# A change to a kernel

A Trainium2 kernel in raw Bass. Each change is traced through the code before it is run; then its result is given, and at the end why.

## The inputs

From the reference program:

~~~python
D_MODEL = 1024
BATCH = 1
SEQ = 1024
DEPTH = 1
N_MEM = 256
EPS = 1e-5
NEG_INF = -1e30
H_A = 8
HD_A = 64
D_A = H_A * HD_A
WIN_DIL = ((128, 1), (512, 4), (2048, 16))
BLK = 128
D_B = D_MODEL - D_A
S5_CH = 16
S5_G = D_B // S5_CH
S5_P = 64
D_IN = 3 * D_A + D_B
NUM_BUCKETS = 32
REL_MAX_DIST = 2048
H_X = 4
HD_X = 128
D_X = H_X * HD_X
N_EXPERTS = 32
TOP_K = 4
D_FF = D_MODEL
SWIGLU_ALPHA = 1.702
SWIGLU_LIMIT = 7.0
MOE_BLOCK = 128
kernel_name = "hybrid_dilated_s5_moe_trunk"
_drawn_inputs = setup_inputs
def setup_inputs(seed: int = 0) -> dict:
    key = jax.random.key(seed)
    ks = iter(jax.random.split(key, 40))
    def nrm(shape, scale):
        return scale * jax.random.normal(next(ks), shape, jnp.float32)
    def gain(shape):
        return 1.0 + nrm(shape, 0.01)
    L = DEPTH
    n_idx = jnp.arange(S5_P, dtype=jnp.float32)
    return {
        "x": nrm((BATCH, SEQ, D_MODEL), 1.0),
        "mem": nrm((BATCH, N_MEM, D_MODEL), 1.0),
        "rel_bias": nrm((NUM_BUCKETS, H_A), 0.2),
        "norm_mix": gain((L, D_MODEL)),
        "w_in": nrm((L, D_MODEL, D_IN), D_MODEL ** -0.5),
        "s5_a_re": -0.5 + nrm((L, S5_G, S5_P), 0.01),
        "s5_a_im": math.pi * n_idx + nrm((L, S5_G, S5_P), 0.01),
        "s5_b_re": nrm((L, S5_G, S5_P, S5_CH), (2 * S5_CH) ** -0.5),
        "s5_b_im": nrm((L, S5_G, S5_P, S5_CH), (2 * S5_CH) ** -0.5),
        "s5_c_re": nrm((L, S5_G, S5_CH, S5_P), (2 * S5_P) ** -0.5),
        "s5_c_im": nrm((L, S5_G, S5_CH, S5_P), (2 * S5_P) ** -0.5),
        "s5_log_dt": jax.random.uniform(next(ks), (L, S5_G), jnp.float32,
                                        math.log(1e-3), math.log(1e-1)),
        "s5_d": nrm((L, D_B), 1.0),
        "w_glu": nrm((L, D_B, D_B), D_B ** -0.5),
        "b_glu": nrm((L, D_B), 0.01),
        "g_out_attn": gain((L, D_A)),
        "g_out_ssm": gain((L, D_B)),
        "w_out": nrm((L, D_MODEL, D_MODEL), D_MODEL ** -0.5),
        "norm_xattn": gain((L, D_MODEL)),
        "norm_mem": gain((L, D_MODEL)),
        "w_xq": nrm((L, D_MODEL, D_X), D_MODEL ** -0.5),
        "w_xkv": nrm((L, D_MODEL, 2 * D_X), D_MODEL ** -0.5),
        "w_xo": nrm((L, D_X, D_MODEL), D_X ** -0.5),
        "norm_moe": gain((L, D_MODEL)),
        "w_router": nrm((L, D_MODEL, N_EXPERTS), D_MODEL ** -0.5),
        "b_router": nrm((L, N_EXPERTS), 0.01),
        "w1": nrm((L, N_EXPERTS, D_MODEL, 2 * D_FF), D_MODEL ** -0.5),
        "b1": nrm((L, N_EXPERTS, 2 * D_FF), 0.01),
        "w2": nrm((L, N_EXPERTS, D_FF, D_MODEL), D_FF ** -0.5),
        "b2": nrm((L, N_EXPERTS, D_MODEL), 0.01),
        "norm_final": gain((D_MODEL,)),
    }
def setup_inputs(seed=0):
    import zlib
    import numpy as np
    out = dict(_drawn_inputs(seed))
    spreads = {}
    factors = {'s5_a_re': 64.0,
     'b_glu': 5.786,
     'g_out_attn': 3.736,
     'g_out_ssm': 3.739,
     'norm_xattn': 8.0,
     'norm_mem': 8.0,
     'b1': 64.0,
     'b2': 64.0,
     'norm_final': 30.762,
     'norm_moe': 8.0,
     'b_router': 8.0}
    for name, (base, spread) in spreads.items():
        noise = np.random.default_rng([zlib.crc32(name.encode()), seed]).standard_normal(out[name].shape)
        drawn = base * np.exp(spread * noise) if base else spread * noise
        out[name] = __import__('jax').numpy.asarray(drawn.astype(out[name].dtype))
    for name, factor in factors.items():
        out[name] = (out[name] * factor).astype(out[name].dtype)
    return out
~~~

## The kernel

This version passes the check below. Parts that the changes do not touch are left out, as marked.

~~~python
import math
from collections import namedtuple
from contextlib import ExitStack
import numpy as np
import concourse.bass as bass
from concourse import mybir
F32 = mybir.dt.float32
I32 = mybir.dt.int32
U32 = mybir.dt.uint32
ACT = mybir.ActivationFunctionType
ALU = mybir.AluOpType
AX = mybir.AxisListType
P = 128
D = 1024
S = 1024
NB = S // P
KC = D // P
# ... lines 18 to 20 left out
D_A = H_A * HD_A
WIN_DIL = ((128, 1), (512, 4), (2048, 16))
NUM_BUCKETS, REL_MAX = 32, 2048
D_B = D - D_A
MB = D_B // P
CH = 16
G = D_B // CH
ST = 64
T = 8
J = S // T
N_MEM, H_X, HD_X = 256, 4, 128
E, TOPK, F = 32, 4, 1024
LIMIT, ALPHA = 7.0, 1.702
LINE = 1152
WIN = 256
# ... lines 36 to 38 left out
L1S, SLOTS = 8, 12
# ... lines 40 to 43 left out
def shape_constants():
# ... lines 45 to 51 left out
    held = sum(((dist % d == 0) & (dist >= 0) & (dist <= w)).astype(np.float64) for w, d in WIN_DIL)
# ... lines 53 to 56 left out
class Chain:
    def __init__(self, eng, sem):
        self.eng, self.sem, self.n = eng, sem, 0
    def step(self, ins):
        self.n += 1
        ins.then_inc(self.sem, 1)
        return self.n
    def link(self, ins):
        self.eng.wait_ge(self.sem, self.step(ins))
def memory(nc, ctx):
    m = {}
    def at(name, kib, shape, dt=F32):
# ... lines 69 to 190 left out
    at("idx_s", 172, [P, WIN], I32)
    at("gate_l", 173, [P, WIN])
    at("list_t", 176, [P, 2, WIN])
    at("outT", 182, [P, KC, WIN])
    at("orow0", 190, [P, D])
    at("orow1", 194, [P, D])
    at("glu", 198, [P, 2, 2, WIN])
    at("lin", 202, [P, 2, 2, WIN])
    at("fin", 0, [P, NB, D])
    at("fout", 80, [P, NB, D])
# ... lines 201 to 206 stand in the diff
def root(nc, m, ch, col, width, n=1):
    cols = slice(col, col + n)
    ch.link(nc.gpsimd.tensor_scalar(m.ss[:, cols], m.ss[:, cols], width * EPS, None, ALU.add))
    ch.link(nc.gpsimd.tensor_tensor(m.rs[:, cols], m.ss[:, cols], m.half[:, 0:1].to_broadcast([P, n]), ALU.pow))
# ... lines 211 to 217 stand in the diff
    u_out, lam_ok, lam_act, s5_step, act_step, prep_ok = (sem(n) for n in ("u_out", "lam_ok", "lam_act", "s5_step", "act_step", "prep_ok"))
    lam_inv = sem("lam_inv")
    units = [(a.w_in, slice(3 * D_A, 4 * D_A)), (a.w_in, slice(D_A, 2 * D_A)), (a.w_in, slice(2 * D_A, 3 * D_A)),
             (a.w_in, slice(0, D_A)), (a.w_xkv, slice(0, 512)), (a.w_xkv, slice(512, 1024))]
    PRM, CRE, B1G, B2G, MEMG = 16, 17, 19, 20, 21
    @block.sync
    def _(sp):
# ... lines 225 to 233 stand in the diff
            sp.wait_ge(grouped, 8 * (n - 1))
            sp.dma_start((m.wa0 if n % 2 == 0 else m.wa1)[:], chunked(*units[n])).then_inc(w_in[n], 16)
# ... lines 236 to 255 left out
    def proj_dst(i):
        bank = m.ps[:, 4 + i % 4, :]
        if i < 8:
            c, half = divmod(i, 2)
            dst = m.uT[:, c, :].rearrange("p (s j) -> p j s", s=T)[:, half * (J // 2):(half + 1) * (J // 2), :]
# ... lines 261 to 269 left out
        if i < 36:
            return m.kmT[:, i - 32, :], m.ps[:, 4 + i % 4, 0:N_MEM], 1.0
# ... lines 272 to 294 stand in the diff
                act.wait_ge(squared, b)
            nc.scalar.activation(m.junk[:], m.xrow[:, b], ACT.Square, accum_out=m.ss[:, b:b + 1]).then_inc(squared, 1)
        def evac_tr(j):
            act.wait_ge(transposed, j + 1)
            dst, src, g = tr_evac(j, None)
            nc.scalar.activation(dst, src, ACT.Copy if g is None else ACT.Identity, **({} if g is None else {"scale": g})).then_inc(tr_act, 1)
        def evac_pj(i):
            act.wait_ge(grouped, i + 1)
            if i == 24:
# ... lines 304 to 310 stand in the diff
                act.wait_ge(par_in, 48)
                nc.scalar.activation(m.lam[:, 2, 1:2], m.lam[:, 2, 0:1], ACT.Exp).then_inc(lam_act, 1)
            if j == 8:
                act.wait_ge(lam_ok, 1)
                nc.scalar.activation(m.lam[:, 5, :], m.lam[:, 3, :], ACT.Exp).then_inc(lam_act, 1)
# ... lines 316 to 325 stand in the diff
            nc.scalar.activation(m.junk[:], m.memrow[:, b], ACT.Square, accum_out=m.ss[:, NB + b:NB + b + 1]).then_inc(squared, 1)
        for j in range(22, 29, 2):
            evac_tr(j)
        for i in range(32, 38, 2):
            evac_pj(i)
    @block.vector
    def _(dve):
# ... lines 333 to 335 left out
        def evac_tr(j):
            dve.wait_ge(transposed, j + 1)
            dst, src, g = tr_evac(j, None)
            if g is None:
                nc.vector.tensor_copy(dst, src).then_inc(tr_dve, 1)
            else:
                nc.vector.tensor_scalar(dst, src, g, None, ALU.mult).then_inc(tr_dve, 1)
        def evac_pj(i):
            dve.wait_ge(grouped, i + 1)
            if i == 25:
                dve.wait_ge(u_out, 16)
            dst, src, s = proj_dst(i)
# ... lines 348 to 354 stand in the diff
        for j in range(9, 16, 2):
# ... lines 356 to 365 stand in the diff
            evac_tr(j)
        for i in range(33, 38, 2):
            evac_pj(i)
    @block.tensor
    def _(pe):
# ... lines 371 to 374 left out
        def put(j, sources, width=P):
            free_bank(j)
            for i, src in enumerate(sources):
                rows = src.shape[0]
                last = nc.tensor.transpose(m.ps[:, j % 4, i * width:i * width + rows], src, m.ident[0:rows, 0:rows])
            last.then_inc(transposed, 1)
        for half in range(2):
# ... lines 382 to 395 stand in the diff
            if i >= 4:
                pe.wait_ge(pj_act if i % 2 == 0 else pj_dve, (i - 4) // 2 + 1)
            for k in range(KC):
# ... lines 399 to 404 stand in the diff
            w = m.wa0 if n % 2 == 0 else m.wa1
            pe.wait_ge(w_in[n], 16)
            if n == 2:
                for b in range(NB):
# ... lines 409 to 414 stand in the diff
        pe.wait_ge(scaled, NB + 2)
        for k in range(KC):
            put(MEMG + k, [m.memrow[:, b, k * P:(k + 1) * P] for b in range(2)])
        pe.wait_ge(tr_act, 15)
        pe.wait_ge(tr_dve, 14)
        pe.wait_ge(w_in[4], 16)
        for c in range(H_X):
            project(lambda k: m.wa0[:, k, c * P:(c + 1) * P], lambda k: m.memT[:, k, :], N_MEM)
        pe.wait_ge(w_in[5], 16)
# ... lines 424 to 426 left out
    def _(pool):
# ... lines 428 to 432 left out
        ch = Chain(pool, s5_step)
        ch.link(nc.gpsimd.memset(m.half[:], -0.5))
        for b in range(NB):
            pool.wait_ge(squared, b + 1)
            root(nc, m, ch, b, D).then_inc(rooted, 1)
        lam = m.lam
# ... lines 439 to 443 left out
        pool.sem_inc(lam_ok, 1)
# ... lines 445 to 451 left out
        src = lam[:, 4, :]
        for c in (c1, c2, c3):
            ch.link(ts(lam[:, 11, :], lam[:, 10, :], c, None, ALU.mult))
            ch.link(tt(lam[:, 6, :], src, lam[:, 11, :], ALU.subtract))
            src = lam[:, 6, :]
# ... lines 457 to 462 left out
        pool.sem_inc(lam_ok, 1)
# ... lines 464 to 470 left out
        pool.sem_inc(lam_ok, 1)
# ... lines 472 to 480 left out
        for dst, s in ((8, 14), (9, 14), (10, 15), (11, 15), (13, 12)):
            ch.link(nc.gpsimd.tensor_copy(lam[:, dst, :], lam[:, s, :]))
        for dst, s in ((14, 5), (15, 5)):
            ch.link(nc.gpsimd.tensor_copy(lam[:, dst, :], lam[:, s, :]))
        pool.sem_inc(prep_ok, 1)
        pool.wait_ge(tr_act, PRM // 2 + 1)
# ... lines 487 to 501 left out
        for dst, half, part, sign in ((F12[up, 0], up, 0, 1.0), (F12[dn, 0], dn, 1, -1.0), (F12[up, 1], up, 1, -1.0),
                                      (F12[dn, 1], dn, 0, -1.0)):
            ch.link(ts(dst, Pw[half, :, part, :], sign, None, ALU.mult))
        for dst, half, part, sign in ((G12[up, 0], up, 0, 1.0), (G12[dn, 0], dn, 1, 1.0), (G12[up, 1], up, 1, -1.0),
                                      (G12[dn, 1], dn, 0, 1.0)):
            ch.link(ts(dst, Pw[half, 0:T, part, :], sign, None, ALU.mult))
        ch.link(nc.gpsimd.tensor_copy(m.a8[:, 0, :], Pw[:, T, 0, :]))
        for dst, half, sign in ((m.a8[up, 1], up, 1.0), (m.a8[dn, 1], dn, -1.0), (m.a8[up, 2], up, -1.0), (m.a8[dn, 2], dn, 1.0)):
# ... lines 510 to 514 left out
        pool.wait_ge(b_in, 64)
# ... lines 516 to 527 left out
        pool.wait_ge(tr_dve, (CRE + 1) // 2)
        pool.wait_ge(tr_act, (CRE + 1) // 2 + 1)
# ... lines 530 to 534 left out
        for b in range(NB, NB + N_MEM // P):
            pool.wait_ge(squared, b + 1)
            root(nc, m, ch, b, D).then_inc(rooted, 1)
def phase_b(nc, block, m, a, sem):
# ... lines 539 to 543 left out
    def copied(eng, i):
        eng.wait_ge(b_dve if evac_by[i] == "dve" else b_act, evac_by[:i + 1].count(evac_by[i]))
    @block.sync
    def _(sp):
        sp.wait_ge(line_ok, 3)
        sp.dma_start(a.line_dram, m.line[:]).then_inc(line_out, 16)
        for s in range(T):
            sp.dma_start(m.U[s * CH:(s + 1) * CH], a.u_dram[:, s * J:(s + 1) * J].rearrange("(g c) j -> c g j", c=CH)).then_inc(U_in, 16)
# ... lines 552 to 558 left out
        for s in range(T):
            sp.dma_start(m.M1[s * CH:(s + 1) * CH], a.kp_dram[:, :, 112 - CH * s:240 - CH * s]).then_inc(m1_in, 16)
        sp.wait_ge(skewed, 16 * H_A)
    def evac(eng, engine, i):
# ... lines 563 to 566 left out
        if i < B0:
            copy(m.Krow[:, 4 * i:4 * i + 4, :], bank[0:CH]).then_inc(done, 1)
        elif i < V0:
            g = 4 * (i - B0)
            copy(m.Bm[:, g:g + 4, 0:P], bank)
            copy(m.Bm[:, g:g + 4, P:P + ST], bank[:, :, 0:ST]).then_inc(done, 1)
# ... lines 573 to 598 left out
    def _(dve):
# ... lines 600 to 602 left out
        dve.wait_ge(U_in, 16 * T)
# ... lines 604 to 607 left out
    def _(pe):
# ... lines 609 to 626 left out
        pe.wait_ge(U_in, 16 * T)
# ... lines 628 to 633 left out
        pe.wait_ge(m1_in, 16 * T)
# ... lines 635 to 642 left out
def phase_c(nc, block, m, a, sem):
    bias_in = [sem(f"bias_in{h}") for h in range(H_A)]
    scored, maxed, exped, probs_t, probs_copied, valued, normed, c_step, scan_step = (
        sem(n) for n in ("scored", "maxed", "exped", "probs_t", "probs_copied", "valued", "normed", "c_step", "scan_step"))
# ... lines 647 to 649 left out
    before = [sum(halves[:i]) for i in range(N + 1)]
    @block.sync
    def _(sp):
        for h in range(H_A):
            src = bass.AP(a.skew_dram.tensor, h * P * (LINE + 1) + P - 1, [[LINE, P], [1, S]])
# ... lines 655 to 700 left out
        ch = Chain(dve, c_step)
# ... lines 702 to 725 left out
    def _(act):
        for i, (h, q) in enumerate(tiles):
# ... lines 728 to 733 left out
            nc.scalar.activation(m.pr[:, i % 2, 0:keys], m.sc[:, i % 2, 0:keys], ACT.Exp, bias=m.neg[:, i % 8:i % 8 + 1], scale=-1.0,
                                 accum_out=m.den[:, i % 8:i % 8 + 1]).then_inc(exped, 1)
# ... lines 736 to 758 left out
def phase_d(nc, block, m, a, sem):
    wglu_in, wout_in, h_in, yg_out, y_in = sem("wglu_in"), [sem("wout_in0"), sem("wout_in1")], sem("h_in"), sem("yg_out"), sem("y_in")
    wxq_in, wxo_in = sem("wxq_in"), sem("wxo_in")
    filled, d_act, d_dve = sem("filled"), sem("d_act"), sem("d_dve")
    gelued, sq_a, sq_b, sq_h, rooted_d, step_pool, step_dve, step_act = (
        sem(n) for n in ("gelued", "sq_a", "sq_b", "sq_h", "rooted_d", "step_pool", "step_dve", "step_act"))
    gated, scaled_b, h_ready, xn_ready, maxed_x, exped_x, px_ready, y_added = (
        sem(n) for n in ("gated", "scaled_b", "h_ready", "xn_ready", "maxed_x", "exped_x", "px_ready", "y_added"))
    groups, at = [], {}
    def plan(name, count, by):
        at[name] = len(groups)
# ... lines 770 to 788 left out
    def copied(eng, i):
        eng.wait_ge(d_dve if groups[i] == "dve" else d_act, groups[:i + 1].count(groups[i]))
# ... lines 791 to 812 left out
    def _(sp):
# ... lines 814 to 818 left out
        for t in range(T):
            sp.dma_start(a.y_dram[:, :, t, :].rearrange("g c j -> c g j"), m.yg[t * CH:(t + 1) * CH]).then_inc(yg_out, 16)
        sp.wait_ge(yg_out, 16 * T)
        sp.dma_start(m.yT[:], a.y_dram.rearrange("(m g) c t j -> (g c) m t j", m=MB)).then_inc(y_in, 16)
        sp.wait_ge(filled, at["SS"])
        sp.dma_start(m.wd0[:], chunked(a.w_xq, slice(0, 512))).then_inc(wxq_in, 16)
        sp.wait_ge(filled, at["HT"])
# ... lines 826 to 828 left out
    def _(pe):
        count = [0]
        def group(emit):
# ... lines 832 to 834 left out
            emit(bank(i)).then_inc(filled, 1)
# ... lines 836 to 884 left out
        for half in range(2):
            pe.wait_ge(xn_ready, 4 * (half + 1))
# ... lines 887 to 917 left out
    def _(dve):
        ch = Chain(dve, step_dve)
        for q in range(8):
            n = at["Y"] + q
            dve.wait_ge(filled, n + 1)
# ... lines 923 to 926 left out
        def add_to_h(name, i, col):
            b, n = divmod(i, 2)
            dve.wait_ge(filled, at[name] + i + 1)
# ... lines 930 to 935 left out
        dve.wait_ge(rooted_d, 1)
# ... lines 937 to 939 left out
        for i in range(8):
            c, half = divmod(i, 2)
            copied(dve, at["GL"] + i)
            dst = m.ybT[:, c, :].rearrange("p (j t) -> p t j", t=T)[:, 4 * half:4 * half + 4, :]
# ... lines 944 to 946 left out
        for c in range(MB):
            dve.wait_ge(sq_b, c + 1)
            nc.vector.tensor_scalar(m.ybT[:, c, :], m.ybT[:, c, :], m.g_ob[:, c:c + 1], None, ALU.mult).then_inc(scaled_b, 1)
        dve.wait_ge(filled, at["SS"] + 1)
        nc.vector.tensor_copy(m.ss[:, 18:26], bank(at["SS"])[:, 0:NB]).then_inc(d_dve, 1)
        dve.wait_ge(rooted_d, 2)
        copied(dve, at["PA"] + 15)
        def norm(b):
            dve.wait_ge(rooted_d, 3 + b)
            dst = (m.xn, m.xnb)[b // 4][:, b % 4, :]
            nc.vector.tensor_scalar(dst, m.h[:, b], m.rs[:, b:b + 1], None, ALU.mult).then_inc(xn_ready, 1)
# ... lines 958 to 968 left out
        def softmax_front(blk):
            for n in range(4):
                g = at[("S", blk)] + n
                dve.wait_ge(filled, g + 1)
# ... lines 973 to 985 left out
        for blk in range(8):
# ... lines 987 to 990 left out
            dve.wait_ge(filled, g + 1)
# ... lines 992 to 995 left out
            dve.wait_ge(filled, at[("O", blk)] + 1)
# ... lines 997 to 1001 left out
    def _(act):
        ch = Chain(act, step_act)
# ... lines 1004 to 1011 left out
        act.sem_inc(sq_a, 1)
        copied(act, at["YA"] + 7)
        for i in range(8):
            c, half = divmod(i, 2)
            act.wait_ge(filled, at["GL"] + i + 1)
            nc.scalar.activation(m.gate_s[:, c, half * 512:(half + 1) * 512], bank(at["GL"] + i), ACT.Sigmoid,
                                 bias=m.bglu[:, c:c + 1]).then_inc(d_act, 1)
        for c in range(MB):
            act.wait_ge(gated, 2 * (c + 1))
            nc.scalar.activation(m.sq[:, c, :], m.ybT[:, c, :], ACT.Square).then_inc(sq_b, 1)
        for b in range(NB):
            copied(act, at["PB"] + 2 * b + 1)
            ch.link(nc.scalar.activation(m.junkd[:], m.h[:, b], ACT.Square, accum_out=m.ss[:, b:b + 1]))
            act.sem_inc(sq_h, 1)
# ... lines 1026 to 1029 left out
        def exps(blk):
            for n in range(4):
# ... lines 1032 to 1035 left out
                ch.link(nc.scalar.activation(m.px[:, i % 8, :], bank(at[("S", blk)] + n)[:, 0:N_MEM], ACT.Exp, scale=scale_x,
                                             bias=m.negx[:, i % 8:i % 8 + 1], accum_out=m.denx[:, i % 8:i % 8 + 1]))
                act.sem_inc(exped_x, 1)
                act.sem_inc(d_act, 1)
        exps(0)
        for blk in range(8):
            if blk + 1 < 8:
                exps(blk + 1)
            g = at[("T", blk)]
            act.wait_ge(filled, g + 1)
# ... lines 1046 to 1051 stand in the diff
        pool.wait_ge(sq_a, 1)
        root(nc, m, ch, 10, D_A, NB).then_inc(rooted_d, 1)
        copied(pool, at["SS"])
        root(nc, m, ch, 18, D_B, NB).then_inc(rooted_d, 1)
# ... lines 1056 to 1064 stand in the diff
    PAIRS = NB * TOPK
    def copied(eng, i):
        if i < HT + 16:
            eng.wait_ge(e_act if i % 2 == 0 else e_dve, i // 2 + 1)
        else:
            eng.wait_ge(e_dve, 8 + i - LG + 1)
# ... lines 1071 to 1073 left out
    def _(sp):
        sp.dma_start(a.acc_dram[0:S].rearrange("(b p) d -> p b d", p=P), m.h[:]).then_inc(acc_out, 16)
        sp.dma_start(a.acc_dram[S:S + WIN].rearrange("(b p) d -> p b d", p=P), m.h[:, 0:WIN // P]).then_inc(acc_out, 16)
        for half in range(2):
            sp.wait_ge(xn3, 4 * (half + 1))
# ... lines 1079 to 1092 stand in the diff
            nc.scalar.activation(m.hT[:, k, half * 512:(half + 1) * 512], bank(i), ACT.Identity, scale=m.g_moe[:, k:k + 1]).then_inc(e_act, 1)
        act.wait_ge(diffed, 1)
        nc.scalar.activation(m.gates[:, :, 0:TOPK], m.gates[:, :, 0:TOPK], ACT.Exp).then_inc(exped, 1)
    @block.tensor
    def _(pe):
        for half in range(2):
            pe.wait_ge(xn3, 4 * (half + 1))
            for k in range(KC):
# ... lines 1101 to 1105 left out
                last.then_inc(filled, 1)
# ... lines 1107 to 1114 left out
        last.then_inc(filled, 1)
# ... lines 1116 to 1118 left out
        nc.tensor.matmul(bank(RK)[:, 0:NB * E], m.tri[:], mask, start=True, stop=True).then_inc(filled, 1)
        nc.tensor.matmul(bank(RK + 1)[:, 0:NB * E], m.ones[:], mask, start=True, stop=True).then_inc(filled, 1)
        for n in range(PAIRS):
            pe.wait_ge(onehots, 3 * (n + 1))
            nc.tensor.matmul(bank(LS), m.lo[:, n % 4, :], m.hi[:, n % 4].rearrange("p a w -> p (a w)"),
                             start=(n == 0), stop=(n == PAIRS - 1)).then_inc(filled, 1)
    @block.vector
    def _(dve):
# ... lines 1127 to 1133 stand in the diff
            half, k = divmod(i, 8)
            dve.wait_ge(filled, i + 1)
            v.tensor_scalar(m.hT[:, k, half * 512:(half + 1) * 512], bank(i), m.g_moe[:, k:k + 1], None, ALU.mult).then_inc(e_dve, 1)
        dve.wait_ge(filled, LG + 1)
# ... lines 1138 to 1161 left out
        dve.wait_ge(filled, RK + 2)
        ch.link(v.memset(m.pref[:, 0, :], 0.0))
        for b in range(NB):
            ch.link(v.tensor_tensor(m.pref[:, b + 1, :], m.pref[:, b, :], bank(RK + 1)[:, b * E:(b + 1) * E], ALU.add))
# ... lines 1166 to 1171 stand in the diff
        dve.wait_ge(ch.sem, ch.n)
        rk, lof, hif = m.dest[:, 0], m.dest[:, 1], m.dest[:, 2]
# ... lines 1174 to 1180 left out
        ch.link(v.scalar_tensor_tensor(out=hif.rearrange("p (b k) -> p b k", k=TOPK), in0=m.idxf[:, :, 0:TOPK], scalar=float(S // P),
                                       in1=rk.rearrange("p (b k) -> p b k", k=TOPK), op0=ALU.mult, op1=ALU.add))
        dve.wait_ge(xn_out, 32)
        for n in range(PAIRS):
            if n >= 4:
                dve.wait_ge(filled, RK + 2 + n - 3)
            b, k = divmod(n, TOPK)
            v.tensor_scalar(m.lo[:, n % 4, :], m.iota_w[:, 0:P], lof[:, n:n + 1], None, ALU.is_equal).then_inc(onehots, 1)
            v.tensor_scalar(m.hi[:, n % 4, 0, :], m.iota_w[:], hif[:, n:n + 1], m.tok1[:, b:b + 1], ALU.is_equal, ALU.mult).then_inc(onehots, 1)
            v.tensor_scalar(m.hi[:, n % 4, 1, :], m.iota_w[:], hif[:, n:n + 1], m.gates[:, b, k:k + 1], ALU.is_equal, ALU.mult).then_inc(onehots, 1)
        dve.wait_ge(filled, LS + PAIRS)
# ... lines 1192 to 1195 left out
        ch.link(v.scalar_tensor_tensor(out=m.list_t[:, 1], in0=empty, scalar=4096.0, in1=tok, op0=ALU.mult, op1=ALU.add))
        ch.link(v.tensor_scalar(m.idx_g[:], m.list_t[:, 1], -1.0, None, ALU.add))
        ch.link(v.tensor_tensor(empty, empty, m.dumpid[:], ALU.mult))
        ch.link(v.tensor_tensor(empty, empty, tok, ALU.add))
# ... lines 1200 to 1206 stand in the diff
        g.iota(m.iota_w[:], [[1, WIN]], base=0, channel_multiplier=0, allow_small_or_imprecise_dtypes=True).then_inc(consts, 1)
        g.iota(m.tok1[:], [[P, NB]], base=1, channel_multiplier=1, allow_small_or_imprecise_dtypes=True)
        g.iota(m.dumpid[:], [[0, WIN // 2], [P, 2]], base=DUMP + 1, channel_multiplier=1, allow_small_or_imprecise_dtypes=True).then_inc(consts, 1)
# ... lines 1210 to 1218 stand in the diff
    def window(e, w, left):
        body(e, w, eng.snap(done, min_val=0, max_val=E * NWIN), left)
        eng.reg_add(done, done, 1)
    with eng.Fori(0, E) as e:
        eng.reg_load(count, m.cnt_i[0:1, bass.ds(e, 1)])
        held = eng.snap(count, min_val=0, max_val=S)
        with eng.If(held > 0):
            window(e, 0, held)
        with eng.If(held > WIN):
            with eng.Fori(1, NWIN) as w:
                left = eng.snap(held - w * WIN)
                with eng.If(left > 0):
# ... lines 1231 to 1237 stand in the diff
    l2_full, biased, o_full, o_ready, step_f, init_f, idx_step = (
        sem(n) for n in ("l2_full", "biased", "o_full", "o_ready", "step_f", "init_f", "idx_step"))
    sx_step = sem("sx_step")
    psum_init, rows_in, rows_out, pool_seen, act_seen, warmed, pe_seen = (sem(n) for n in ("psum_init", "rows_in", "rows_out", "pool_seen", "act_seen", "warmed", "pe_seen"))
    JF = F // P
    def parts(width):
        return 2 * (width // P)
    def by_width(eng, left, body):
        with eng.If(left < P + 1):
            body(P)
        with eng.If(left > P):
            body(WIN)
# ... lines 1250 to 1273 stand in the diff
        for r in (left1, left2, column1, column2, gathers1, scatters1):
            pool.reg_mov(r, 0)
        xg, orow = (m.xg0, m.xg1), (m.orow0, m.orow1)
        last_row, last_token = pool.to_reg(S + WIN - 1), pool.to_reg(S - 1)
        def value(r, top):
            return pool.snap(r, min_val=0, max_val=top)
        def scatter(half):
            pool.indirect_dma_start(a.acc_dram, bass.IndirectOffsetOnAxis(m.sx[:, half:half + 1], 0), orow[half][:], None,
                                    bounds_check=last_row, oob_is_err=True, compute_op=ALU.add).then_inc(scattered[half], 16)
        def scatter_rows(n):
            with pool.If(n > 1):
                g.tensor_copy(m.sx[:], m.idx_s[:, bass.ds(value(column2, WIN - 2), 2)]).then_inc(sx_step, 1)
                pool.wait_ge(sx_step, n + 1)
            pool.wait_ge(o_ready, n * 4 + 1)
            pool.sem_inc(pool_seen, 1)
            scatter(0)
            with pool.If(value(left2, S) > P):
                scatter(1)
# ... lines 1292 to 1294 left out
            pool.sem_inc(rows_out, 1)
# ... lines 1296 to 1300 left out
        def body(e, w, n, left):
            pool.wait_ge(x_full, n * 4 + 1)
            g.tensor_copy(m.gx[:], m.idx_g[:, bass.ds(e * 8 + w * 2, 2)]).then_inc(idx_step, 1)
            pool.wait_ge(idx_step, n + 1)
            pool.sem_inc(pool_seen, 1)
# ... lines 1306 to 1311 left out
            pool.sem_inc(rows_in, 1)
# ... lines 1313 to 1319 left out
    @block.tensor
    def _(pe):
# ... lines 1322 to 1328 stand in the diff
        def transposed(n, k, per):
            if k % per == 0:
                pe.wait_ge((xt_act, xt_dve)[k // per % 2], n * 4 + per * (k // per // 2 + 1))
        def product(out, n, s, j, moving, ks, W, ready=None):
            if j % 2 == 0 and ks[0] == 0:
                pe.wait_ge(w_in[s], n * 16 + 16)
# ... lines 1335 to 1352 left out
        def transposes_out(n, width):
            pe.wait_ge(biased, n * KC + KC)
# ... lines 1355 to 1362 left out
        def task(n, W):
            transposes_in(n, P if W <= P else WIN)
            per = KC // parts(P if W <= P else WIN)
            for j in range(JF):
                bank = m.ps[:, 2 + j % 3, :]
                if j >= 3:
                    pe.wait_ge(lin_ok, n * JF + j - 2)
# ... lines 1370 to 1372 left out
                last.then_inc(l1_full, 1)
# ... lines 1374 to 1379 left out
            for j in range(2):
                product(m.ps[:, 5 + j, 0:W], n, L1S, j, m.act, late, W).then_inc(l2_full, 1)
            for j in range(2, KC):
                if j >= 3:
                    pe.wait_ge(biased, n * KC + KC + j - 2)
                product(m.ps[:, 5 + j % 3, 0:W], n, L1S + j // 2, j, m.act, range(JF), W).then_inc(l2_full, 1)
        def body(e, w, n, left):
            kind = pe.snap((left + (S - 1)) >> 4) - S // STEP
            for W in WIDTHS:
                at = W // STEP - 1
                with (pe.If(kind < WIDTHS[0] // STEP) if W == WIDTHS[0] else pe.If(kind > at - 1) if W == WIN else pe.If(kind == at)):
# ... lines 1391 to 1395 left out
        pe.sem_inc(pe_seen, 1)
        by_width(pe, pe.snap(before, min_val=0, max_val=S), lambda width: transposes_out(n, width))
    @block.vector
# ... lines 1399 to 1404 stand in the diff
            bank, b, i = m.ps[:, 2 + j % 3, :], (j // 2) % 2, j % 2
            if i == 0:
                dve.wait_ge(acted, n * 4 + j // 2 + 1)
            dve.wait_ge(l1_full, n * JF + JF + j + 1)
            v.tensor_scalar(m.glu[:, b, i, 0:C], bank[:, 0:C], m.b1T[:, bass.ds(e * 16 + j, 1)], LIMIT, ALU.add, ALU.min).then_inc(glu_ok, 1)
            v.tensor_scalar(m.lin[:, b, i, 0:C], bank[:, WIN:WIN + C], m.b1T[:, bass.ds(e * 16 + JF + j, 1)], LIMIT + 1, ALU.add, ALU.min).then_inc(lin_ok, 1)
        def back(n, p, C):
# ... lines 1412 to 1416 left out
            dve.wait_ge(lin_ok, n * JF + 2 * p + 2)
            v.scalar_tensor_tensor(out=m.act[:, js, 0:C], in0=lin, scalar=1.0 - LIMIT, in1=sg, op0=ALU.max, op1=ALU.mult).then_inc(acted, 1)
        def body_of(e, n, C):
            count = parts(C)
            per = KC // count
            for q in range(1, count, 2):
                dve.wait_ge(x_full, n * 4 + 1 + (q + 1) * (4 // count))
                for i in range(per):
                    k = per * q + i
                    v.tensor_scalar(m.xT[:, k, 0:C], m.ps[:, 1, C * i:C * i + C], m.g_moe[:, k:k + 1], None, ALU.mult).then_inc(xt_dve, 1)
# ... lines 1427 to 1432 left out
            for j in range(KC):
                dve.wait_ge(l2_full, n * KC + KC + j + 1)
# ... lines 1435 to 1444 stand in the diff
        act.sem_inc(o_ready, 1)
        before, column = act.alloc_register("before_act"), act.alloc_register("column_act")
# ... lines 1447 to 1451 left out
        def rows_of(n, width, warm=True):
# ... lines 1453 to 1456 left out
            for o in range(count):
                half, q = divmod(o, 2)
                act.wait_ge(o_full, n * 4 + (o + 1) * (4 // count))
                act.sem_inc(act_seen, 1)
                nc.scalar.activation((m.orow0, m.orow1)[half][:, q * 512:(q + 1) * 512], m.ps[:, o % 2, :], ACT.Identity,
                                     scale=m.gate_l[:, bass.ds(act.snap(column, min_val=0, max_val=WIN - 2) + half, 1)]).then_inc(o_ready, 4 // count)
        def body_of(e, n, C):
# ... lines 1464 to 1466 left out
            for q in range(0, count, 2):
                act.wait_ge(x_full, n * 4 + 1 + (q + 1) * (4 // count))
                for i in range(per):
                    k = per * q + i
                    nc.scalar.activation(m.xT[:, k, 0:C], m.ps[:, 0, C * i:C * i + C], ACT.Identity, scale=m.g_moe[:, k:k + 1]).then_inc(xt_act, 1)
            for p in range(4):
                act.wait_ge(glu_ok, n * JF + 2 * p + 2)
# ... lines 1474 to 1482 left out
        by_width(act, act.snap(before, min_val=0, max_val=S), lambda width: rows_of(n, width, warm=False))
def phase_g(nc, block, m, a, sem):
# ... lines 1485 to 1495 left out
    def _(act):
        ch = Chain(act, act_g)
        act.dma_start(m.gfin[:], a.norm_final.rearrange("(a n) -> a n", a=1).to_broadcast([P, D])).then_inc(g_in, 16)
        for b in range(NB):
            act.wait_ge(f_in[b], 16)
            ch.link(nc.scalar.activation(m.jf[:], m.fin[:, b], ACT.Square, accum_out=m.ss[:, b:b + 1]))
            act.sem_inc(sq_f, 1)
    @block.gpsimd
    def _(pool):
        ch = Chain(pool, step_g)
        for b in range(NB):
            pool.wait_ge(sq_f, b + 1)
            root(nc, m, ch, b, D).then_inc(root_f, 1)
# ... lines 1509 to 1517 left out
def hybrid_trunk_kernel(nc, aps):
    aps = dict(aps, **{name: nc.dram_tensor(name, shape, F32).ap() for name, shape in _SCRATCH.items()})
    a = namedtuple("Arrays", aps)(**aps)
    with ExitStack() as ctx:
        ctx.enter_context(nc.allow_non_contiguous_dma(reason="gains and parameters stand by column, a few KB in all"))
        m = memory(nc, ctx)
        for phase in PHASES:
            held = []
            def sem(name):
                held.append(nc.alloc_semaphore(name=name))
# ... lines 1528 to 1533 stand in the diff
_STACKED = ("norm_mix", "w_in", "s5_a_re", "s5_a_im", "s5_b_re", "s5_b_im", "s5_c_re", "s5_c_im", "s5_log_dt", "s5_d",
            "w_glu", "b_glu", "g_out_attn", "g_out_ssm", "w_out", "norm_xattn", "norm_mem", "w_xq", "w_xkv", "w_xo",
            "norm_moe", "w_router", "b_router", "w1", "b1", "w2", "b2", "x", "mem")
# ... lines 1537 to 1555 left out
~~~

## The check

Each version is built for the chip and then run in the instruction-level simulator with its race detector on. The run must end, and the outputs must be finite and agree with the reference within bounds. A version can fail by a data race, a semaphore race, a deadlock, NaN or inf, wrong values, a read of memory that it has not written, or a refusal by the build. The simulator fills memory that was never written with NaN and refuses most reads of bytes that still belong to an earlier tile. The race detector takes semaphore waits and drains, with what follows from them, as order. Queue order serves between TensorE's matmuls and transposes, except in the row-tile case below; on another engine it does not order a compute instruction's write after an earlier compute instruction's read, whatever the distance. It also counts as data races, when nothing orders them, two engines on one PSUM bank and 32-partition quadrant, reads included; two matmuls from different row tiles of one tiling mode into one bank and quadrant; and two Pool instructions in which different Q7 cores both read or both write the same 16 partitions, the cores being counted from each operand's start partition. A wait on an engine's compute instruction covers its earlier compute instructions. Most reads of SBUF or PSUM bytes last written under another tensor's name are refused, padding included.

## Change 1, to the kernel above

~~~diff
--- before.py
+++ after.py
@@ -201,6 +201,7 @@
     at("gfin", 112, [P, D])
     at("jf", 116, [P, D])
     m["ps"] = ctx.enter_context(nc.psum_tensor("ps", [P, 8, 512], F32))
+    m["w_in"] = [nc.alloc_semaphore(name=f"we_in{s}") for s in range(SLOTS)]
     return namedtuple("Memory", m)(**m)
 def chunked(w, cols):
     return w[:, cols].rearrange("(k p) n -> p k n", p=P)
@@ -211,7 +212,7 @@
     return nc.gpsimd.tensor_scalar(m.rs[:, cols], m.rs[:, cols], math.sqrt(width), None, ALU.mult)
 def phase_a(nc, block, m, a, sem):
     x_in = [sem(f"x_in{b}") for b in range(NB)]
-    mem_in, par_in, c_in, b_in, gain_in, bn_in = (sem(n) for n in ("mem_in", "par_in", "c_in", "b_in", "gain_in", "bn_in"))
+    mem_in, par_in, c_in, b_in, gain_in, mix_in, bn_in = (sem(n) for n in ("mem_in", "par_in", "c_in", "b_in", "gain_in", "mix_in", "bn_in"))
     w_in = [sem(f"wa_in{i}") for i in range(6)]
     ident_ok, squared, rooted, scaled, transposed = (sem(n) for n in ("ident_ok", "squared", "rooted", "scaled", "transposed"))
     tr_act, tr_dve, pj_act, pj_dve, grouped = (sem(n) for n in ("tr_act", "tr_dve", "pj_act", "pj_dve", "grouped"))
@@ -225,9 +226,27 @@
         sp.dma_start(m.xrow[:, 0], a.x[0:P]).then_inc(x_in[0], 16)
         for b in range(1, NB):
             sp.dma_start(m.xrow[:, b], a.x[b * P:(b + 1) * P]).then_inc(x_in[b], 16)
-            if b in (3, 7):
-                n = b // 4
-                sp.dma_start(m.wa0[:] if n == 0 else m.wa1[:], chunked(*units[n])).then_inc(w_in[n], 16)
+            if b == 3:
+                sp.dma_start(m.g_mix[:], a.norm_mix.rearrange("(k p) -> p k", p=P)).then_inc(mix_in, 16)
+                sp.dma_start(m.lam[:, 0, :], a.s5_a_re).then_inc(par_in, 16)
+                sp.dma_start(m.lam[:, 1, :], a.s5_a_im).then_inc(par_in, 16)
+                sp.dma_start(m.lam[:, 2, 0:1], a.s5_log_dt.rearrange("(g a) -> g a", a=1)).then_inc(par_in, 16)
+        sp.dma_start(m.wa0[:], chunked(*units[0])).then_inc(w_in[0], 16)
+        sp.dma_start(m.wa1[:], chunked(*units[1])).then_inc(w_in[1], 16)
+        for dst, src in ((m.g_x, a.norm_xattn), (m.g_mem, a.norm_mem), (m.g_moe, a.norm_moe),
+                         (m.g_oa, a.g_out_attn), (m.g_ob, a.g_out_ssm), (m.bglu, a.b_glu)):
+            sp.dma_start(dst[:], src.rearrange("(k p) -> p k", p=P)).then_inc(gain_in, 16)
+        for r, src in enumerate((a.s5_c_re, a.s5_c_im)):
+            for dup in range(2):
+                sp.dma_start(m.Cn[:, :, r, dup * ST:(dup + 1) * ST],
+                              src.rearrange("g c p -> (g c) p").rearrange("(i q) p -> q i p", i=4)).then_inc(c_in, 16)
+        for r, src in enumerate((a.s5_b_re, a.s5_b_im)):
+            for dup in range(2):
+                sp.dma_start(m.Bri[dup * ST:(dup + 1) * ST, r], src.rearrange("g p c -> p g c")).then_inc(b_in, 16)
+        sp.dma_start(m.bn[:, 0:4], a.b1.rearrange("e (c f) -> (e c) f", f=P).rearrange("(i q) f -> q i f", i=4)).then_inc(bn_in, 16)
+        sp.dma_start(m.bn[:, 4:6], a.b2.rearrange("e (c f) -> (e c) f", f=P).rearrange("(i q) f -> q i f", i=2)).then_inc(bn_in, 16)
+        for t in range(T):
+            sp.dma_start(m.dskip[t * CH:(t + 1) * CH, :], a.s5_d.rearrange("(g c) -> c g", c=CH)).then_inc(gain_in, 16)
         sp.wait_ge(transposed, 16)
         sp.dma_start(m.memrow[:], a.mem.rearrange("(b p) d -> p b d", p=P)).then_inc(mem_in, 16)
         for n in range(2, 6):
@@ -272,23 +291,6 @@
         return m.vm[:, i - 36, :], bank, 1.0
     @block.scalar
     def _(act):
-        for dst, src in ((m.g_mix, a.norm_mix), (m.g_x, a.norm_xattn), (m.g_mem, a.norm_mem), (m.g_moe, a.norm_moe),
-                         (m.g_oa, a.g_out_attn), (m.g_ob, a.g_out_ssm), (m.bglu, a.b_glu)):
-            act.dma_start(dst[:], src.rearrange("(k p) -> p k", p=P)).then_inc(gain_in, 16)
-        act.dma_start(m.lam[:, 0, :], a.s5_a_re).then_inc(par_in, 16)
-        act.dma_start(m.lam[:, 1, :], a.s5_a_im).then_inc(par_in, 16)
-        act.dma_start(m.lam[:, 2, 0:1], a.s5_log_dt.rearrange("(g a) -> g a", a=1)).then_inc(par_in, 16)
-        for r, src in enumerate((a.s5_c_re, a.s5_c_im)):
-            for dup in range(2):
-                act.dma_start(m.Cn[:, :, r, dup * ST:(dup + 1) * ST],
-                              src.rearrange("g c p -> (g c) p").rearrange("(i q) p -> q i p", i=4)).then_inc(c_in, 16)
-        for r, src in enumerate((a.s5_b_re, a.s5_b_im)):
-            for dup in range(2):
-                act.dma_start(m.Bri[dup * ST:(dup + 1) * ST, r], src.rearrange("g p c -> p g c")).then_inc(b_in, 16)
-        act.dma_start(m.bn[:, 0:4], a.b1.rearrange("e (c f) -> (e c) f", f=P).rearrange("(i q) f -> q i f", i=4)).then_inc(bn_in, 16)
-        act.dma_start(m.bn[:, 4:6], a.b2.rearrange("e (c f) -> (e c) f", f=P).rearrange("(i q) f -> q i f", i=2)).then_inc(bn_in, 16)
-        for t in range(T):
-            act.dma_start(m.dskip[t * CH:(t + 1) * CH, :], a.s5_d.rearrange("(g c) -> c g", c=CH)).then_inc(gain_in, 16)
         for b in range(NB):
             act.wait_ge(x_in[b], 16)
             if b:
@@ -304,7 +306,7 @@
                 act.wait_ge(u_out, 16)
             dst, src, s = proj_dst(i)
             nc.scalar.activation(dst, src, ACT.Copy, scale=s).then_inc(pj_act, 1)
-        act.wait_ge(gain_in, 16 * 15)
+        act.wait_ge(mix_in, 16)
         for j in range(0, 16, 2):
             evac_tr(j)
             if j == 2:
@@ -316,10 +318,13 @@
         act.wait_ge(lam_ok, 2)
         nc.scalar.activation(m.lam[:, 8, :], m.lam[:, 6, :], ACT.Sin).then_inc(lam_act, 1)
         nc.scalar.activation(m.lam[:, 9, :], m.lam[:, 7, :], ACT.Sin).then_inc(lam_act, 1)
+        for i in range(0, 4, 2):
+            evac_pj(i)
         for j in (16, 18, 20):
             evac_tr(j)
-        for i in range(0, 32, 2):
+        for i in range(4, 32, 2):
             evac_pj(i)
+        act.wait_ge(gain_in, 16 * 14)
         for b in range(N_MEM // P):
             act.wait_ge(mem_in, 16)
             act.wait_ge(squared, NB + b)
@@ -348,7 +353,7 @@
             nc.vector.tensor_scalar(dst, src, s, None, ALU.mult).then_inc(pj_dve, 1)
         for b in range(4):
             norm(b, m.xrow[:, b])
-        dve.wait_ge(gain_in, 16 * 15)
+        dve.wait_ge(mix_in, 16)
         for j in (1, 3, 5, 7):
             evac_tr(j)
             norm(4 + j // 2, m.xrow[:, 4 + j // 2])
@@ -356,10 +361,13 @@
             evac_tr(j)
         dve.wait_ge(lam_ok, 3)
         nc.vector.reciprocal(m.lam[:, 6, :], m.lam[:, 6, :]).then_inc(lam_inv, 1)
+        for i in range(1, 4, 2):
+            evac_pj(i)
         for j in (17, 19):
             evac_tr(j)
-        for i in range(1, 32, 2):
+        for i in range(5, 32, 2):
             evac_pj(i)
+        dve.wait_ge(gain_in, 16 * 14)
         for b in range(N_MEM // P):
             norm(NB + b, m.memrow[:, b])
         for j in range(21, 29, 2):
@@ -382,14 +390,6 @@
             pe.wait_ge(scaled, 4 * (half + 1))
             for k in range(KC):
                 put(8 * half + k, [m.xrow[:, 4 * half + i, k * P:(k + 1) * P] for i in range(4)])
-        pe.wait_ge(prep_ok, 1)
-        put(PRM, [m.lam[:, 8 + 2 * q:10 + 2 * q, :].rearrange("g a p -> g (a p)") for q in range(4)], width=G)
-        pe.wait_ge(c_in, 64)
-        for r in range(2):
-            put(CRE + r, [m.Cn[:, i, r, :] for i in range(4)])
-        pe.wait_ge(bn_in, 32)
-        put(B1G, [m.bn[:, i] for i in range(4)])
-        put(B2G, [m.bn[:, 4 + i] for i in range(2)])
         group = [0]
         def project(weights, moving, width):
             i = group[0]
@@ -399,6 +399,15 @@
                 last = nc.tensor.matmul(m.ps[:, 4 + i % 4, 0:width], weights(k), moving(k), start=(k == 0), stop=(k == KC - 1))
             group[0] += 1
             return last.then_inc(grouped, 1)
+        def parameters():
+            pe.wait_ge(prep_ok, 1)
+            put(PRM, [m.lam[:, 8 + 2 * q:10 + 2 * q, :].rearrange("g a p -> g (a p)") for q in range(4)], width=G)
+            pe.wait_ge(c_in, 64)
+            for r in range(2):
+                put(CRE + r, [m.Cn[:, i, r, :] for i in range(4)])
+            pe.wait_ge(bn_in, 32)
+            put(B1G, [m.bn[:, i] for i in range(4)])
+            put(B2G, [m.bn[:, 4 + i] for i in range(2)])
         pe.wait_ge(tr_act, 8)
         pe.wait_ge(tr_dve, 8)
         for n in range(4):
@@ -409,6 +418,8 @@
                     project(lambda k: m.xnT[:, k, b * P:(b + 1) * P], lambda k: w[:, k, :], 512)
             else:
                 for c in range(4):
+                    if n == 0 and c == 2:
+                        parameters()
                     for half in range(2):
                         project(lambda k: w[:, k, c * P:(c + 1) * P],
                                        lambda k: m.xnT[:, k, half * 512:(half + 1) * 512], 512)
@@ -1046,6 +1057,10 @@
             if blk:
                 copied(act, at[("O", blk - 1)])
             nc.scalar.activation(m.pxT[:, 0, :], bank(g), ACT.Copy).then_inc(d_act, 1)
+        for b in range(NB):
+            copied(act, at["XO"] + 2 * b + 1)
+            ch.link(nc.scalar.activation(m.junkd[:], m.h[:, b], ACT.Square, accum_out=m.ss[:, b:b + 1]))
+            act.sem_inc(sq_h, 1)
     @block.gpsimd
     def _(pool):
         ch = Chain(pool, step_pool)
@@ -1056,9 +1071,13 @@
         for b in range(NB):
             pool.wait_ge(sq_h, b + 1)
             root(nc, m, ch, b, D).then_inc(rooted_d, 1)
+        pool.wait_ge(xn_ready, NB)
+        for b in range(NB):
+            pool.wait_ge(sq_h, NB + b + 1)
+            root(nc, m, ch, b, D).then_inc(rooted_d, 1)
 def phase_e(nc, block, m, a, sem):
     wr_in, acc_out, xn_out = sem("wr_in"), sem("acc_out"), sem("xn_out")
-    sq3, root3, xn3, step_pool, step_dve, step_act = (sem(n) for n in ("sq3", "root3", "xn3", "step_pool_e", "step_dve_e", "step_act_e"))
+    xn3, step_dve = sem("xn3"), sem("step_dve_e")
     filled, e_act, e_dve = sem("filled_e"), sem("e_act"), sem("e_dve")
     consts, diffed, exped, mask_ok, onehots, gates_ok = (sem(n) for n in ("consts", "diffed", "exped_e", "mask_ok", "onehots", "gates_ok"))
     HT, LG, RK, LS = 0, 16, 17, 19
@@ -1079,14 +1098,14 @@
             sp.dma_start(a.xn_dram[512 * half:512 * half + 512].rearrange("(b p) d -> p b d", p=P), (m.xn, m.xnb)[half][:]).then_inc(xn_out, 16)
         sp.wait_ge(acc_out, 32)
         sp.wait_ge(xn_out, 32)
+        sp.wait_ge(xn3, NB)
+        sp.wait_ge(filled, 16)
+        for s in range(SLOTS):
+            sp.dma_start(m.we[s][:], slot_source(a, s, 0)).then_inc(m.w_in[s], 16)
     @block.scalar
     def _(act):
-        ch = Chain(act, step_act)
         act.dma_start(m.wr[:], a.w_router.rearrange("(k p) n -> p k n", p=P)).then_inc(wr_in, 16)
         act.dma_start(m.br[:], a.b_router.rearrange("(a n) -> a n", a=1)).then_inc(wr_in, 16)
-        for b in range(NB):
-            ch.link(nc.scalar.activation(m.junkd[:], m.h[:, b], ACT.Square, accum_out=m.ss[:, b:b + 1]))
-            act.sem_inc(sq3, 1)
         for i in range(0, 16, 2):
             half, k = divmod(i, 8)
             act.wait_ge(filled, i + 1)
@@ -1127,7 +1146,6 @@
         ch = Chain(dve, step_dve)
         v = nc.vector
         for b in range(NB):
-            dve.wait_ge(root3, b + 1)
             dst = (m.xn, m.xnb)[b // 4][:, b % 4, :]
             v.tensor_scalar(dst, m.h[:, b], m.rs[:, b:b + 1], None, ALU.mult).then_inc(xn3, 1)
         for i in range(1, 16, 2):
@@ -1166,6 +1184,7 @@
         ch.link(v.tensor_tensor(m.rank[:].rearrange("p b e -> p (b e)"), bank(RK)[:, 0:NB * E],
                                 m.pref[:, 0:NB, :].rearrange("p b e -> p (b e)"), ALU.add))
         ch.link(v.tensor_copy(m.cnt_i[:], m.pref[0:1, NB, :]))
+        ch.link(v.tensor_scalar(m.cnt_i[:, 0:1], m.pref[0:1, NB, 0:1], 1.0, None, ALU.max))
         dve.sem_inc(e_dve, 2)
         for k in range(TOPK):
             ch.step(v.tensor_tensor(m.m4[:, :, k, :], m.m4[:, :, k, :], m.rank[:], ALU.mult))
@@ -1200,7 +1219,6 @@
         ch.link(v.tensor_scalar(m.idx_s[:], empty, -1.0, None, ALU.add))
     @block.gpsimd
     def _(pool):
-        ch = Chain(pool, step_pool)
         g = nc.gpsimd
         g.memset(m.tri[:], 1.0).then_inc(consts, 1)
         g.iota(m.iota_e[:], [[1, E]], base=0, channel_multiplier=0, allow_small_or_imprecise_dtypes=True)
@@ -1210,9 +1228,14 @@
         pool.wait_ge(consts, 1)
         g.affine_select(out=m.tri[:], in_=m.tri[:], compare_op=ALU.is_gt, fill=0.0, base=0, pattern=[[1, P]],
                         channel_multiplier=-1).then_inc(consts, 1)
-        for b in range(NB):
-            pool.wait_ge(sq3, b + 1)
-            root(nc, m, ch, b, D).then_inc(root3, 1)
+def slot_source(a, s, e):
+    if s < L1S:
+        lo = F * (s % 2) + WIN * (s // 2)
+        src = a.w1[bass.ds(e, 1), :, lo:lo + WIN]
+    else:
+        lo = WIN * (s - L1S)
+        src = a.w2[bass.ds(e, 1), :, lo:lo + WIN]
+    return src.rearrange("o (k p) n -> p (o k) n", p=P)
 def each_task(eng, m, name, body):
     done, count = eng.alloc_register(f"tasks_{name}"), eng.alloc_register(f"count_{name}")
     eng.reg_mov(done, 0)
@@ -1231,7 +1254,7 @@
                     window(e, w, left)
     return done
 def phase_f(nc, block, m, a, sem):
-    w_in = [sem(f"we_in{s}") for s in range(SLOTS)]
+    w_in = m.w_in
     gathered, scattered = [sem("gathered0"), sem("gathered1")], [sem("scattered0"), sem("scattered1")]
     x_full, xt_act, xt_dve, l1_full, glu_ok, lin_ok, swished, acted = (
         sem(n) for n in ("x_full", "xt_act", "xt_dve", "l1_full", "glu_ok", "lin_ok", "swished", "acted"))
@@ -1250,24 +1273,21 @@
     @block.sync
     def _(sp):
         def body(e, w, n, left):
-            for s in range(SLOTS):
-                if s < L1S:
-                    lo = F * (s % 2) + WIN * (s // 2)
-                    src = a.w1[bass.ds(e, 1), :, lo:lo + WIN]
-                    sp.wait_ge(l1_full, n * JF + 2 * (s // 2) + 2)
-                else:
-                    lo = WIN * (s - L1S)
-                    src = a.w2[bass.ds(e, 1), :, lo:lo + WIN]
-                    sp.wait_ge(l2_full, n * KC + 2 * (s - L1S) + 2)
-                sp.dma_start(m.we[s][:], src.rearrange("o (k p) n -> p (o k) n", p=P)).then_inc(w_in[s], 16)
+            with sp.If(n > 0):
+                for s in range(SLOTS):
+                    if s < L1S:
+                        sp.wait_ge(l1_full, n * JF + 2 * (s // 2) + 2)
+                    else:
+                        sp.wait_ge(l2_full, n * KC + 2 * (s - L1S) + 2)
+                    sp.dma_start(m.we[s][:], slot_source(a, s, e)).then_inc(w_in[s], 16)
         each_task(sp, m, "sp", body)
     @block.gpsimd
     def _(pool):
         g = nc.gpsimd
-        for buf in (m.xg0, m.xg1, m.orow0, m.orow1, m.outT):
+        for buf in (m.xg0, m.xg1):
             g.memset(buf[:], 0.0).then_inc(init_f, 1)
         g.iota(m.sx[:], [[P, 2]], base=DUMP, channel_multiplier=1).then_inc(init_f, 1)
-        pool.wait_ge(init_f, 6)
+        pool.wait_ge(init_f, 3)
         pool.sem_inc(sx_step, 2)
         left1, left2, column1, column2, gathers1, scatters1 = (
             pool.alloc_register(r) for r in ("left1", "left2", "column1", "column2", "gathers1", "scatters1"))
@@ -1322,7 +1342,7 @@
         pe.sem_inc(l1_full, JF)
         pe.sem_inc(l2_full, KC)
         pe.sem_inc(x_full, 1)
-        pe.wait_ge(init_f, 6)
+        pe.wait_ge(init_f, 3)
         pe.wait_ge(psum_init, 1)
         before = pe.alloc_register("before_pe")
         pe.reg_mov(before, 0)
@@ -1399,6 +1419,9 @@
     def _(dve):
         v = nc.vector
         v.memset(m.ps[:, 2:8, :], 0.0).then_inc(psum_init, 1)
+        for buf in (m.outT, m.orow0, m.orow1):
+            v.memset(buf[:], 0.0).then_inc(psum_init, 1)
+        dve.wait_ge(psum_init, 4)
         dve.sem_inc(biased, KC)
         dve.sem_inc(acted, 2)
         def front(e, n, j, C):
@@ -1435,10 +1458,9 @@
                 v.tensor_scalar(m.outT[:, j, 0:C], m.ps[:, 5 + j % 3, 0:C], m.b2T[:, bass.ds(e * KC + j, 1)], None, ALU.add).then_inc(biased, 1)
         def body(e, w, n, left):
             by_width(dve, left, lambda C: body_of(e, n, C))
-        dve.wait_ge(init_f, 6)
         lin_bias = m.b1T[:].rearrange("p (e h j) -> p e h j", h=2, j=JF)[:, :, 1, :]
         v.tensor_scalar(lin_bias, lin_bias, 1.0, None, ALU.add).then_inc(psum_init, 1)
-        dve.wait_ge(psum_init, 2)
+        dve.wait_ge(psum_init, 5)
         each_task(dve, m, "dve", body)
     @block.scalar
     def _(act):
@@ -1528,6 +1550,8 @@
                 return held[-1]
             with nc.Block() as block:
                 phase(nc, block, m, a, sem)
+            if phase is PHASES[-1]:
+                held.extend(m.w_in)
             nc.clear_and_free_semaphores(held)
             nc.all_engine_barrier()
 PHASES = [phase_a, phase_b, phase_c, phase_d, phase_e, phase_f, phase_g]
~~~

### Trace

1. Hunks in order.
 - memory(): twelve semaphores `we_in{s}` go into `m["w_in"]`.
 - phase_a, setup: `mix_in` is added. The parameter loads move from the ACT queue to the SP queue, and `gain_in` loses one DMA.
 - phase_a, ACT and DVE: they wait on `mix_in` first and on `gain_in` at 16*14 later. `evac_pj` for groups 0..3 moves ahead of `evac_tr` 16..20.
 - phase_a, PE: `parameters()` now runs after four projections.
 - phase_d: ACT squares `m.h` again after XO, and Pool computes eight more roots into `m.rs`.
 - phase_e: its own squares and roots go. SP prefetches twelve slots into `m.we`. `cnt_i[0]` is raised to at least 1.
 - phase_f: SP skips its loads at n = 0. Pool no longer clears `orow0`, `orow1` and `outT`; DVE clears them under `psum_init`. The `init_f` waits fall from 6 to 3, and DVE's goes.
 - end: `m.w_in` is freed with the last phase.

2. Phase_a counts. `gain_in` gets six gains plus T = 8 `dskip` loads, 14 DMAs, so 16*14 is the full total. `mix_in` has one DMA and is awaited at 16. `par_in` 3 x 16 = 48, `c_in` 4 x 16 = 64, `b_in` 64 and `bn_in` 32 all match the printed waits. Every such wait asks for the whole total, so no partial DMA completion can meet it. The printed lines hold no other `gain_in` wait. Gain reads: `evac_tr` 0..15 needs `g_mix`, covered by `mix_in`; the MEMG evacuations from j = 21 come after the `gain_in` wait on both engines.

3. Can the new phase_a order deadlock? PE puts j = 0..15, waits `tr_act` 8 and `tr_dve` 8, and projects groups 0..3 (c = 0, 1) into banks 4..7. It then puts j = 16..20 into banks 0..3 and 0, then projects groups 4 and up. ACT evacuates tr 0..14, pj 0 and 2, tr 16, 18, 20, then pj 4 and up. DVE does tr 1..15, pj 1 and 3, tr 17 and 19, then pj 5 and up. The sequences agree. `prep_ok` needs Pool, which needs `lam_act` and `lam_inv`; ACT and DVE issue these before their moved `evac_pj`. Group 4 waits `pj_act` 1, from pj 0. Pool's wait `tr_act` >= 9 is met by tr 16. SP's `wa0` reload waits `grouped` >= 8, which is all of unit 0. No cycle appears. Whether `uT` shares bytes with `Cn` or `bn` depends on omitted addresses.

4. Phase_d squares. `copied(act, at["XO"] + 2 * b + 1)` waits for the second half of block b. Could ACT overwrite `m.ss[:, b]` while Pool's earlier root still uses it? DVE's XO additions come after its `norm` calls, each behind `rooted_d` 3 + b, and a wait on a DVE instruction covers its earlier ones. Pool's first root is therefore finished. Could Pool overwrite `m.rs[:, b]` before `norm` reads it? `pool.wait_ge(xn_ready, NB)` counts the eight norm outputs, so no. `sq_h` reaches 8 in the first pass, and the second pass is awaited at 9..16. `junkd` writes are linked one after another. What stands at `junkd`'s address late in phase_d is left out.

5. Phase_e. The DVE norm reads `m.rs` and `m.h` across the phase boundary, where `nc.Block()` ends and `nc.all_engine_barrier()` stands. The prefetch waits `acc_out` 32, `xn_out` 32, `xn3` 8 and `filled` 16, so readers of `h`, `xn` and `xnb` in the copy, norm and transposes are done. Which other buffers the slots share is left out. The new `cnt_i` line is linked after the copy and touches one element on partition 0, so no write order is lost.

6. Is the first task always expert 0, as the prefetch with `slot_source(a, s, 0)` assumes? The count is at least 1, so `held > 0` holds at e = 0 and the first `window` has n = 0. At n = 0 SP issues nothing, and PE waits `w_in[s]` >= 16, which the phase_e DMA supplies. At n = 1 SP waits `l1_full` >= 8 + 2*(s//2) + 2, which PE raises only after reading the slot. The value then goes 16 to 32. The semaphores are not in phase_e's `held`, so they are not cleared in between. This closes.

7. DVE clears in phase_f. The increments are ps 1, `outT` 2, `orow0` 3, `orow1` 4, then `lin_bias` 5. `dve.wait_ge(psum_init, 4)` precedes `dve.sem_inc(biased, KC)`. PE's `transposes_out` at n = 0 waits `biased` >= 8, so its `outT` read follows the clear. ACT's `orow` writes wait `o_full` from PE after that, so they follow the `orow` clears too. The `outT` and ACT sides close.

8. Who else reads `orow0`? `scatter_rows` calls `scatter(0)`, a DMA with source `orow[half][:]`. The column copy is inside `pool.If(n > 1)`, while `scatter(0)` is not. The presets `sx` = DUMP rows and `pool.sem_inc(sx_step, 2)` serve trips 0 and 1: n = 2 copies and waits 3. So trips 0 and 1 appear to scatter dummy rows. On trip 0 the source is the cleared `orow0`, since ACT has written nothing.

9. Which wait orders that read behind DVE's clear? On trip 0 it is `pool.wait_ge(o_ready, n * 4 + 1)`, that is 1. `act.sem_inc(o_ready, 1)` is the first line of the ACT body, with no wait in front of it, so it says nothing about DVE. Pool's body waits `x_full` >= 1, met by `pe.sem_inc(x_full, 1)`, which stands before PE's `psum_init` wait. Pool's `init_f` wait of 3 covers only `xg0`, `xg1` and `sx`. In the old code Pool cleared `orow0` itself and waited `init_f` >= 6, which ordered the scatter; that edge is gone. No printed Pool line waits on `psum_init` or `biased`.

10. Does another chain reach Pool before trip 0's scatter? The lines around the call of `scatter_rows` are left out, and the diff adds no wait there. The printed waits before it come from ACT's preset, PE's preset and Pool itself. On trip 1, `o_ready` >= 5 follows ACT's rows, hence PE, `biased` and the clear; only trip 0 is exposed. `left2` is 0 then, so only `orow0` is read.

11. Timing does not rescue it. The Trainium skill gives a memset one cycle per element at 0.96 GHz. DVE clears 6 x 512 = 3072 elements of PSUM and 8 x 256 = 2048 of `outT` before the 1024 of `orow0`, about 6.4 microseconds in all. Pool clears two row buffers, then starts its gather and scatter. The scatter could even run first and read bytes left under an earlier buffer's name, but the missing order is a fault on either schedule.

12. Ranking: phase_a counts, the `w_in` handover, the second roots and the ACT/PE side of the clears close on printed lines. The first-trip scatter of `orow0` against DVE's `v.memset(buf[:], 0.0)` has no ordering wait in print. The forecast is a data race on `orow0`, with a refused read of stale bytes as its nearest alternative. An omitted Pool wait that leads back to DVE is the way it could pass.

Verdict before the run: it fails with a data race (chance of passing: 27 in 100).

### Result

The version failed with a data race.

~~~text
RaceCondition: Single-core race (core 0)
READ(orow0_177) without proper synchronization with prior op WRITE(orow0_177) which is DVE instruction #765, but this READ is only synchronized with DVE instructions through #762. The current op is SDMA packets on SWDGE queue 0 (qPoolDynamic) engines 0,1,2,3,4,5,6,7,8,9,10,11,12,13,14,15 (#2 on engine 0).
Prior Instruction I-13696 : DVE Memset out=[dt.float32@orow0_177_set:[[1024, 128], [1, 1024]]] mode=Const constant=0  update:S[psum_init]++1
Current Instruction I-7472 :  PL DMACopy out=[dt.float32@acc_dram_set:[[1024, 1280], [1, 1024]]] in=[dt.float32@orow0_177_set:[[1024, 128], [1, 1024]], dt.int32@sx_170_set:[[2, 128], [1, 1]], R[Pool_val_1279_7401]] queue=qPoolDynamic mode=Copy oob_is_err=True cce_op=AluOpType.add single_packet=False ant_dge_precooked=False  update:S[scattered0]+=16
~~~

## Trying a fix

Step 9 found it: DVE #765 is the `orow0` memset that raises `psum_init`. The SWDGE scatter with `scattered0` reads it ordered only through DVE #762. Pool needs `psum_init` at 4, waited inside `scatter_rows`, the printed reader of both row buffers, leaving gathers free.

~~~diff
--- before.py
+++ after.py
@@ -1305,4 +1305,5 @@
                 g.tensor_copy(m.sx[:], m.idx_s[:, bass.ds(value(column2, WIN - 2), 2)]).then_inc(sx_step, 1)
                 pool.wait_ge(sx_step, n + 1)
+            pool.wait_ge(psum_init, 4)
             pool.wait_ge(o_ready, n * 4 + 1)
             pool.sem_inc(pool_seen, 1)
~~~

Count 4 covers the clears of PSUM, `outT`, `orow0` and `orow1`, so both scatters follow them. The fifth increment comes after DVE's own wait for 4, hence after the counted ones, and later trips find the wait met. DVE needs nothing from Pool to reach 4, so no cycle arises. The remaining risk is a later fault, in the reload of the weight slots or in left-out lines, that this first-trip race hid. Chance of passing: 85 in 100.

The patched version passed the check.

The run confirms that with `pool.wait_ge(psum_init, 4)` before the scatters the check passes; the patched version was not run on a chip. The patch cures the fault. It holds the first scatter, and all that Pool issues after it, until DVE's four clears are done. The try's "leaving gathers free" is therefore true at most of gathers issued before that scatter; the lines that would show their order are left out. Trip 0 reads just `orow0`, for which 3 would do; 4 also covers `orow1`. The wait could also stand after `pool.wait_ge(init_f, 3)`, where it would hold all of Pool's gathers.

## Why change 1 failed

The message states the rule: the read needs proper synchronization with the prior write. In the original kernel Pool cleared `orow0` itself and `pool.wait_ge(init_f, 6)` waited for it.

On a chip (not run) the race is real, since engines order only by semaphores. The dummy indices start at `DUMP`, whose value is left out, so harm to the output is unclear.

The trace in hindsight. The forecast was right. Step 9 decided it.

Steps 2, 6 and 7 hold where recounted: 14 `gain_in` DMAs, and `psum_init` 1 to 4 for the clears and 5 for `lin_bias`. So does step 11's sum: 3072 + 2048 + 1024 = 6144 cycles, 6.4 microseconds.

Step 10 left open an omitted Pool wait around `scatter_rows`; the message settles that none orders this read. Step 8's dummy trips and step 10's `left2` rest partly on left-out lines. Step 11's claim that the scatter may run first is a guess on Pool's timing. Steps 3, 4 and 5 leave shared addresses open; the passing patched version shows no fault there in the simulator.

To carry over. When a buffer's clear moves to another engine and its counting semaphore changes, list every reader that relied on the old wait, DMA sources on pipeline warm-up trips included, and check that at least one wait on its path is met only after the clear; a wait that a preset alone can meet gives no such order unless the preset itself stands behind a wait for the clear, as `dve.sem_inc(biased, KC)` does here, or behind an explicit drain that the clearing engine issues after the clear.
